# A change to a kernel

A Trainium2 kernel in raw Bass. Each change is traced through the code before it is run; then its result is given, and at the end why.

## The inputs

From the reference program:

~~~python
D_MODEL = 1024
BATCH = 1
SEQ = 1024
DEPTH = 2
CTX_LEN = 256
GRID_W = 64
HEAD_DIM = 64
ROPE_BASE = 10000.0
EPS = 1e-6
NEG_INF = -1e30
ATTN_SCALE = HEAD_DIM ** -0.5
Q_BLOCK = 128
N_EVEN = (DEPTH + 1) // 2
N_ODD = DEPTH // 2
A_HEADS = 8
A_KV_HEADS = 2
A_GROUP = A_HEADS // A_KV_HEADS
WINDOW = 128
A_WIDTH = A_HEADS * HEAD_DIM
B_HEADS = 4
B_VDIM = 2 * HEAD_DIM
B_WIDTH = B_HEADS * B_VDIM
EVEN_SPLITS = (A_WIDTH, A_KV_HEADS * HEAD_DIM, A_KV_HEADS * HEAD_DIM, A_WIDTH,
               B_HEADS * 2 * HEAD_DIM, B_HEADS * 2 * HEAD_DIM, B_WIDTH, B_WIDTH)
EVEN_IN = sum(EVEN_SPLITS)
G_HEADS = 4
G_DK = (D_MODEL // 2) // G_HEADS
G_DV = D_MODEL // G_HEADS
G_RANK = 16
G_TAU = 16.0
G_CHUNK = 64
ODD_SPLITS = (G_HEADS * G_DK, G_HEADS * G_DK, G_HEADS * G_DV, G_HEADS * G_DV, G_RANK, G_RANK)
ODD_IN = sum(ODD_SPLITS)
DEPTH_2 = 1
CHUNK = 64
N_META = 16
POOL_GROUPS = 4
POOL_WINDOWS = (2, 4, 8, 16)
POOL_WIDTH = D_MODEL // 4
CONV_WIDTH = D_MODEL // 4
def setup_inputs(seed=0):
    out = dict(first_inputs(seed))
    for name, value in second_inputs(seed + 1).items():
        if name != "x":
            out[name + "_2"] = value
    return out
def setup_inputs(seed=0):
    import zlib
    import numpy as np
    out = dict(_drawn_inputs(seed))
    spreads = {}
    factors = {'a_q_norm': 8.0,
     'a_k_norm': 8.0,
     'a_sink': 8.0,
     'b_q_norm': 4.919,
     'b_k_norm': 5.105,
     'b_lambda_q1': 44.842,
     'b_lambda_k1': 4.551,
     'b_lambda_q2': 3.817,
     'b_lambda_k2': 2.972,
     'b_subln': 3.238,
     'gla_ba_f': 3.615,
     'gla_ba_b': 3.732,
     'norm1_g_2': 3.06,
     'pool_b_2': 23.271,
     'conv_b_2': 17.583,
     'conv_ln_g_2': 17.068,
     'conv_ln_b_2': 29.606,
     'router_g_b_2': 17.62,
     'router_e_b_2': 41.978,
     'final_g_2': 8.013,
     'norm2_g_2': 6.32}
    for name, (base, spread) in spreads.items():
        noise = np.random.default_rng([zlib.crc32(name.encode()), seed]).standard_normal(out[name].shape)
        drawn = base * np.exp(spread * noise) if base else spread * noise
        out[name] = jnp.asarray(drawn.astype(out[name].dtype))
    for name, factor in factors.items():
        out[name] = (out[name] * factor).astype(out[name].dtype)
    return out
~~~

## The kernel

This version passes the check below. Parts that the changes do not touch are left out, as marked.

~~~python
from contextlib import ExitStack
import itertools
import numpy as np
import concourse.bass as bass
from concourse import mybir
F32 = mybir.dt.float32
F32R = mybir.dt.float32r
BF16 = mybir.dt.bfloat16
ALU = mybir.AluOpType
ACT = mybir.ActivationFunctionType
AX = mybir.AxisListType.X
P = 128
D = 1024
KD = D // P
T = 1024
CTX = 256
META = 16
# ... lines 18 to 24 left out
SCALE = HD ** -0.5
# ... lines 26 to 30 left out
NTT = T // P
# ... lines 32 to 40 left out
        self.X = sb("residual", [P, KD, META + NT1])
# ... lines 42 to 50 left out
def shape_constants():
# ... lines 52 to 65 left out
    tok = np.arange(T)
# ... lines 67 to 100 left out
ROUTE_WIDTHS = [("before", P), ("tile_end", 7), ("tile_at", 16), ("spare_off", 16), ("tile_no", 15), ("bound", NTILE + 1), ("column", P),
                ("token_hi", 2 * NTT), ("token_lo", 1), ("order", 4)]
# ... lines 103 to 108 left out
    at, n = {}, 0
    for name, w in widths:
        at[name] = (n, w)
# ... lines 112 to 116 left out
def col(tile, at, name, j=None, w=1):
    o, width = at[name]
# ... lines 119 to 123 left out
        self.eng, self.sem, self.n = eng, sem, 0
# ... lines 125 to 128 left out
def phase(nc, ctx):
    mine = []
    def sb(name, shape, dt=F32):
        return ctx.enter_context(nc.sbuf_tensor(f"{name}_{nc_tag(nc)}", shape, dt))
    def ps(name, shape, dt=F32):
        return ctx.enter_context(nc.psum_tensor(f"{name}_{nc_tag(nc)}", shape, dt))
    def sem(name):
        if not name.startswith("gp_"):
            mine.append(ctx.enter_context(nc.semaphore(f"{name}_{nc_tag(nc)}")))
            return mine[-1]
        return nc.alloc_semaphore(f"{name}_{nc_tag(nc)}")
# ... lines 140 to 147 left out
    return sb, ps, sem
TAGS = {"n": 0, "used": []}
def load_exp_ln(nc):
    nc.scalar.preload_act_table_set("natural_log_exp_and_others")
# ... lines 152 to 163 left out
def setup_phase(nc, E, dram):
    with ExitStack() as ctx:
        sb, ps, sem = phase(nc, ctx)
# ... lines 167 to 191 left out
        def _(eng):
# ... lines 193 to 195 left out
            eng.activation(sg[:], col(E.par, PARAM_AT, "cond"), ACT.Exp, scale=-1.0).then_inc(asteps, 1)
# ... lines 197 to 202 left out
            for i in range(KD):
                if i == KD - 1:
                    eng.wait_ge(rows_done, 1)
                    eng.activation(rows[:, 0:2 * 512], rows_p[:, 0:2, :].rearrange("p b n -> p (b n)"),
                                   ACT.Copy).then_inc(rows_ready, 1)
# ... lines 208 to 283 left out
def gemm_phase(nc, E, wts, jobs, feed, adaln=None, decay_rows=None, spill=None, restore=None, sums=False, branch=None):
    with ExitStack() as ctx:
        sb, ps, sem = phase(nc, ctx)
# ... lines 287 to 463 left out
        def _(eng):
            def round_w(w):
                if w >= wts.loaded:
                    eng.wait_ge(w_in[w % NSTG], 16 * (w // NSTG + 1 - (w % NSTG < wts.loaded)))
                eng.activation(whi[:, w % 2, :], stage[:, w % NSTG, :], ACT.Copy).then_inc(w_hi, 1)
# ... lines 469 to 478 left out
            def out_high(i, t, src):
# ... lines 480 to 482 left out
                eng.activation(outb[:, turn[i] % 2, 0, off:off + n].bitcast(F32R), src, ACT.Copy).then_inc(out_hi, 1)
            def roots(i):
                for t, (off, n) in enumerate(jobs[i].tiles):
# ... lines 486 to 489 left out
                    eng.activation(rs[:, 0:n], aux[0][:, 0:n], ACT.Ln, scale=1.0 / HD, bias=E.eps[:]).then_inc(ms_ready, 1)
                    eng.wait_ge(ms_ready, r + 1)
                    eng.activation(rs[:, 0:n], rs[:, 0:n], ACT.Exp, scale=-0.5).then_inc(rs_ready, 1)
# ... lines 493 to 499 left out
            def mean_root(t):
                off, n = feed.tiles[t]
                eng.wait_ge(ss_done, t + 1)
                eng.activation(rstd(off, n), acc[1][:, t, 0:n], ACT.Ln, scale=1.0 / D, bias=E.eps[:]).then_inc(mean_ready, 1)
                eng.wait_ge(mean_ready, t + 1)
                eng.activation(rstd(off, n), rstd(off, n), ACT.Exp, scale=-0.5).then_inc(rstd_ready, 1)
            def operand_high(i):
# ... lines 507 to 514 left out
                if shift is None:
                    eng.activation(dst, x, ACT.Copy).then_inc(fed_hi, 1)
# ... lines 517 to 544 left out
            for i, j in enumerate(jobs):
                if sums and i >= 1:
                    squares(i - 1)
                if adaln is not None and i == 2:
                    eng.wait_ge(cond_in, 16)
                    eng.activation(ring[:], cond[:], ACT.Exp, scale=-1.0).then_inc(cond_exp, 1)
# ... lines 551 to 558 left out
                for t, (off, n) in enumerate(j.tiles):
# ... lines 560 to 571 left out
                    elif j.kind == "pool":
# ... lines 573 to 575 left out
                        eng.activation(work[:, j.a.f, META + off:META + off + n], src, ACT.Copy).then_inc(free[i % NA], 1)
# ... lines 577 to 579 left out
                    elif j.kind == "rope":
# ... lines 581 to 586 left out
                        eng.activation(xg[:, off:off + n], src, ACT.Copy, scale=j.a.gain).then_inc(free[i % NA], 1)
# ... lines 588 to 591 left out
                    elif j.kind == "gate" and j.a.last:
                        eng.wait_ge(gated, 4 * j.a.f + 2 + t + 1)
                        eng.activation(halves(j.a.hi[:, j.a.f, off:off + n]), merged(t, n), ACT.Copy).then_inc(m_hi, 1)
# ... lines 595 to 598 left out
                if branch is not None and i == 34:
# ... lines 600 to 604 left out
                    eng.activation(work[:, 2, META:META + T], work[:, 2, META:META + T], ACT.Exp, scale=-0.5).then_inc(root_ready, 1)
# ... lines 606 to 610 left out
                if j.kind == "decay":
# ... lines 612 to 614 left out
                    eng.activation(fa[:], fa[:], ACT.Exp, scale=-1.0).then_inc(f_act, 1)
# ... lines 616 to 626 left out
        def _(eng):
# ... lines 628 to 744 left out
            def difference(j, half):
                g, rows, inv = 2 * j + half, slice(64 * half, 64 * half + 64), col(E.con, CONST_AT, "invcnt")
                diff, win, x = work[rows, 6, 0:L2], work[rows, 2 + g, META:], work[rows, j, META:]
                if j and half == 0:
                    eng.wait_ge(pool_done, 1)
                chain(eng.scalar_tensor_tensor(diff, win, 1.0 / 2 ** (g + 1), x, ALU.mult, ALU.subtract))
                chain(eng.tensor_tensor(diff[:, 0:META], win[:, 0:META], inv[rows, META * j:META * j + META], ALU.mult))
                chain(eng.tensor_tensor(diff[:, 0:META], diff[:, 0:META], x[:, 0:META], ALU.subtract))
# ... lines 753 to 893 left out
        def _(eng):
# ... lines 895 to 952 left out
            for i, j in enumerate(jobs):
# ... lines 954 to 962 left out
                if i >= lead:
# ... lines 964 to 967 left out
                    while pending:
# ... lines 969 to 971 left out
            while pending:
                rope_aux(*pending.pop(0))
class Unit:
    def __init__(self, side, q0, blocks, masks=(), rows=1):
        self.side, self.q0, self.blocks, self.masks, self.rows = side, q0, blocks * rows, dict(masks), rows
        blocks = self.blocks
        self.at, n = [], 0
        for _, w in blocks:
            self.at.append(n)
            n += w
        self.width = n
        self.segs = []
        for at, (tok, w) in zip(self.at, blocks):
            last = self.segs[-1] if self.segs else None
            if last and last[1] + last[2] == tok and last[0] // 512 == (at + w - 1) // 512:
                self.segs[-1] = (last[0], last[1], last[2] + w)
            else:
                self.segs.append((at, tok, w))
class Chunk:
    def __init__(self, q, k, v, gate, out, units, sinks=None, frow=None, vcols=None):
        self.q, self.k, self.v, self.gate, self.out, self.units = q, k, v, gate, out, units
        self.sinks, self.frow, self.vcols = sinks, frow, vcols
class ChunkInputs:
# ... lines 995 to 1002 left out
    def loads(self, ch, c):
        s, n = c % 2, []
        for a in range(2):
            for half in range(2):
                rows = slice(64 * half, 64 * half + 64)
                n.append((self.qs[rows, s, a, :].bitcast(F32), ch.q[a][half], self.qk_in[s]))
                n.append((self.kh[rows, s, a, :].bitcast(F32), ch.k[a][0], self.qk_in[s]))
                n.append((self.kl[rows, s, a, :].bitcast(F32), ch.k[a][1], self.qk_in[s]))
# ... lines 1011 to 1015 left out
def attention_phase(nc, E, NT, chunks, mode, inputs, restore=()):
    diff, fox, sink = mode == "diff", mode == "fox", mode == "sink"
    with ExitStack() as ctx:
        sb, ps, sem = phase(nc, ctx)
        WMAX = max(u.width for c in chunks for u in c.units)
# ... lines 1021 to 1025 left out
        oT = sb("o_t", [P, 2, NT])
        pr = sb("probs", [P, 4, WMAX])
        if diff:
            wd = sb("diff_w", [P, 2, WMAX])
        pT = sb("probs_t", [P, 2, WMAX if WMAX % P == 0 else (WMAX // P + 1) * P])
        on = sb("o_n", [P, 4, 2, P])
        osq = sb("o_sq", [P, P])
        st = sb("stats", [P, 4, 3, 2])
        un = sb("unit_stats", [P, 4, 4, 2])
        SBK = -(-WMAX // 512)
        SB1 = SBK if diff else 2
        NTB = 2 if SBK + SB1 < 6 else 1
        NOB = 8 - SBK - SB1 - NTB
        S = [ps("scores0", [P, SBK * 512]), ps("scores1", [P, SB1 * 512])]
        TB = [ps(f"transposed{i}", [P, 512]) for i in range(NTB)]
        OB = [ps(f"outputs{i}", [P, 512]) for i in range(NOB)]
        (scored, maxed, exped, sinked, w_ready, t_done, pv_done, on_ready, out_ready, rows_in, steps) = (
            sem(n) for n in ("scored", "max_ready", "exp_ready", "sink_ready", "diff_ready", "transposed",
                             "pv_done", "o_n_ready", "out_ready", "gp_rows_loaded", "dve_steps"))
        o_read = sem("o_read")
        copied = [sem(f"transposed_copied{i}") for i in range(NTB)]
        ss_ready, ms_ready, root_ready = sem("o_square_ready"), sem("o_mean_ready"), sem("o_root_ready")
        stored = [sem(f"gp_stored{i}") for i in range(2)]
        subln_ready, half_squared = sem("sub_norm_ready"), sem("half_squared")
        restored = sem("residual_restored")
        load_exp_ln(nc)
        block = ctx.enter_context(nc.Block())
        units = [(c, u) for c, ch in enumerate(chunks) for u in ch.units]
        NU = len(units)
        s_of, s_last = [], []
        for q in range(NU * (2 if diff else 1)):
            wide = units[q // 2 if diff else q][1].width > SB1 * 512
            s_of.append(0 if wide or q == 0 else 1 - s_of[-1])
            same = [p for p in range(q) if s_of[p] == s_of[q]]
            s_last.append(same[-1] if same else None)
        per = 2 if diff else 1
        per_out = 1 if diff else 2
        dv = P if diff else HD
        first_unit = [sum(len(ch.units) for ch in chunks[:c]) for c in range(NC + 1)]
        outs_before = [n // per_out for n in first_unit]
        NO = NU // per_out
# ... lines 1067 to 1077 left out
        for c in range(NC):
            for g in range(NG):
                values_at[0 if c == 0 else first_unit[c] - NG + g].append((c, g))
# ... lines 1081 to 1091 left out
        def by_vector(g):
            return not diff and g % 2 == 1
        @block.sync
        def _(eng):
            def load(dst, x, loaded):
                eng.dma_start(dst, x).then_inc(loaded, 16)
            for c, ch in enumerate(chunks):
# ... lines 1099 to 1105 left out
                if c >= 2:
                    eng.wait_ge(out_ready, outs_before[c - 1])
# ... lines 1108 to 1115 left out
        def _(eng):
            def gated(m):
                c, u = units[m]
                g = o_group_no[m]
                eng.wait_ge(copied[g % NTB], g // NTB + 1)
# ... lines 1121 to 1124 left out
                eng.tensor_tensor(o, o, gate[:, c % 2, u.q0:u.q0 + n], ALU.mult).then_inc(out_ready, 1)
            def store(c):
                for m in range(outs_before[c], outs_before[c + 1]):
                    gated(m)
                eng.wait_ge(out_ready, outs_before[c + 1])
# ... lines 1130 to 1147 left out
        def softmaxes(i):
            return [(2 * i + a, a) for a in range(2)] if diff else [(i, units[i][1].side)]
        def part_of(u, h):
            w = u.width // u.rows
            return slice(w * h, w * h + w)
        def copy_group(eng, copy, i, g):
# ... lines 1154 to 1157 left out
            T1 = TB[group_no[i, g] % NTB]
# ... lines 1159 to 1164 left out
            ins.then_inc(copied[group_no[i, g] % NTB], 1)
        @block.scalar
        def _(eng):
            def copy(out, in_):
                return eng.activation(out, in_, ACT.Copy)
            def exps(i, n):
                c, u = units[i]
                for q, a in softmaxes(i)[n:n + 1]:
                    eng.wait_ge(maxed, q + 1)
                    if diff and i >= 2:
                        eng.wait_ge(w_ready, i - 1)
                    if not diff and i >= 4:
                        eng.wait_ge(t_done, group_no[i - 4, len(groups[i - 4]) - 1] + 1)
                    for h in range(u.rows):
                        at = part_of(u, h)
                        ins = eng.activation(pr[:, q % 4, at], S[s_of[q]][:, at], ACT.Exp, bias=st[:, q % 4, 1, h:h + 1],
                                             scale=SCALE, accum_out=st[:, q % 4, 2, h:h + 1])
# ... lines 1182 to 1185 left out
            def root(i):
# ... lines 1187 to 1199 left out
                eng.activation(r, r, ACT.Ln, scale=1.0 / P, bias=E.eps[:]).then_inc(ms_ready, 1)
                eng.wait_ge(ms_ready, i + 1)
                eng.activation(r, r, ACT.Exp, scale=-0.5).then_inc(root_ready, 1)
            def output_copy(m):
# ... lines 1204 to 1211 left out
                eng.activation(oT[:, c % 2, u.q0:u.q0 + n], TB[g % NTB][:, 0:n], ACT.Copy,
                               scale=E.subln[:]).then_inc(copied[g % NTB], 1)
# ... lines 1214 to 1235 left out
        def _(eng):
            chain = Chain(eng, steps)
            def maxes(i, n):
                u = units[i][1]
                for q, a in softmaxes(i)[n:n + 1]:
# ... lines 1241 to 1245 left out
                    s = S[s_of[q]][:, 0:u.width].rearrange("p (h w) -> p h w", h=u.rows)
# ... lines 1247 to 1264 left out
            def output(m):
# ... lines 1266 to 1269 left out
                for h in range(units[i][1].rows):
                    ins = eng.tensor_scalar(on[:, m % 4, h, :], OB[m % NOB][:, P * h:P * h + P], un[:, i % 4, 2, h:h + 1],
# ... lines 1272 to 1279 left out
            def values(c, g):
# ... lines 1281 to 1284 left out
                T1 = TB[number % NTB]
# ... lines 1286 to 1295 left out
                ins.then_inc(copied[number % NTB], 1)
            if diff:
# ... lines 1298 to 1300 left out
            for i in range(NU + 1):
# ... lines 1302 to 1309 left out
                if diff and i + 1 < NU:
# ... lines 1311 to 1316 left out
                if diff:
# ... lines 1318 to 1320 left out
                if diff and j >= 1:
                    normalise(j - 1)
            if diff:
# ... lines 1324 to 1327 left out
        def _(eng):
            def scores(i, n):
# ... lines 1330 to 1332 left out
                if fox and i == first_unit[c]:
                    eng.wait_ge(rows_in, 128 * (c + 1))
                for q, a in softmaxes(i)[n:n + 1]:
                    if s_last[q] is not None:
                        eng.wait_ge(exped, s_last[q] + 1)
                    s, sl, ka = S[s_of[q]], c % 2, a % NK
                    second = q2 if fox else qs
                    masks = {u.at[b]: m for b, m in u.masks.items()}
                    for at, tok, w in u.segs:
                        q0 = u.q0 + P * (at * u.rows // u.width)
                        qcols = slice(q0, q0 + P)
                        inside = [(p0, m) for p0, m in masks.items() if at <= p0 < at + w]
                        eng.matmul(s[:, at:at + w], qs[:, sl, a, qcols], kh[:, sl, ka, tok:tok + w],
                                   start=True, stop=False)
                        for p0, (m0, mw) in inside:
                            eng.matmul(s[:, p0:p0 + mw], E.mask[:, 0:P], E.mask[:, m0:m0 + mw], start=False,
                                       stop=False, skip_group_check=True)
                        mmi = eng.matmul(s[:, at:at + w], second[:, sl, a, qcols], kl[:, sl, ka, tok:tok + w],
                                         start=False, stop=True)
                    mmi.then_inc(scored, 1)
            def transpose_group(number, parts):
                if number >= NTB:
                    eng.wait_ge(copied[number % NTB], number // NTB)
                for dst, src in parts:
                    ins = eng.transpose(dst, src, col(E.con, CONST_AT, "ident"))
                ins.then_inc(t_done, 1)
            def values(c, g):
                eng.wait_ge(v_in, 16 * (c + 1))
                number = v_group_no[c, g]
                T1 = TB[number % NTB]
                parts = []
                for b in range(4 * g, min(4 * g + 4, NB)):
                    w = min(P, NT - b * P)
                    parts.append((T1[0:w, (b - 4 * g) * P:(b - 4 * g + 1) * P], vraw[:, b * P:b * P + w]))
                transpose_group(number, parts)
            def weights_t(i, g):
                u = units[i][1]
                src = wd[:, i % 2, :] if diff else pr[:, i % 4, :]
                if g == 0:
                    if diff:
# ... lines 1373 to 1376 left out
                T1 = TB[group_no[i, g] % NTB]
# ... lines 1378 to 1380 left out
            def pv(i, g):
# ... lines 1382 to 1385 left out
                vc = 0 if diff else chunks[c].vcols[u.side]
                if g == 0 and i == first_unit[c]:
                    for vg in range(NG):
                        number = v_group_no[c, vg]
                        eng.wait_ge(copied[number % NTB], number // NTB + 1)
                eng.wait_ge(copied[n % NTB], n // NTB + 1)
                if g == 0 and m >= NOB:
                    eng.wait_ge(o_read, m - NOB + 1)
                nb = len(u.blocks)
                for b in groups[i][g]:
                    tok, w = u.blocks[b]
                    h, n = divmod(b, nb // u.rows)
                    ins = eng.matmul(OB[m % NOB][:, P * h:P * h + P], pT[0:w, i % 2, b * P:(b + 1) * P],
                                     v[0:w, c % 2, tok // P, vc:vc + dv], start=n == 0, stop=n == nb // u.rows - 1,
                                     skip_group_check=True)
                if g == len(groups[i]) - 1:
                    ins.then_inc(pv_done, 1)
            def output_t(m):
                eng.wait_ge(on_ready if diff else o_read, m + 1)
                transpose_group(o_group_no[m], [(TB[o_group_no[m] % NTB][:, P * h:P * h + P], on[:, m % 4, h, :])
                                                for h in range(units[m][1].rows)])
            for n in range(per):
                scores(0, n)
            for i in range(NU + 1):
                j = i - 1
                G = len(groups[j]) if j >= 0 else 0
                if j >= 0:
# ... lines 1413 to 1415 left out
                    if not diff and j >= 1:
                        for g in range(1, len(groups[j - 1])):
                            pv(j - 1, g)
                if i + 1 < NU:
                    scores(i + 1, 0)
                if G > 1:
                    weights_t(j, 1)
                if diff and i + 1 < NU:
                    scores(i + 1, 1)
# ... lines 1425 to 1431 left out
                if diff:
                    for g in range(1, G):
                        pv(j, g)
            if not diff:
# ... lines 1436 to 1439 left out
class Wide:
    def __init__(self, chunk, pair, side, qh, ql, blocks, pieces, out, gate=None, frow=None, sinks=None):
        self.chunk, self.pair, self.side, self.qh, self.ql = chunk, pair, side, qh, ql
        self.blocks, self.pieces, self.out, self.gate, self.frow, self.sinks = blocks, pieces, out, gate, frow, sinks
def wide_attention_phase(nc, E, NT, units, keys, values, sink, consts, into=None, ahead=(), early={}):
    with ExitStack() as ctx:
        sb, ps, sem = phase(nc, ctx)
# ... lines 1447 to 1466 left out
        SP = [ps(f"scores{i}", [P, 512]) for i in range(3)]
        ST = [ps(f"scores_t{i}", [P, 512]) for i in range(2)]
        O = [ps(f"outputs{i}", [P, 512]) for i in range(2)]
        TR = ps("transposed", [P, 512])
        (pre_done, max_done, es_in, es_ready, rows_ready, t_done, t_copied, st_done, exped, pv_done, ln_ready, root_ready,
         o_read, out_ready, v_in, keys_set, q_set, ones_set, nsc_ready, sel_in, sel_ready, cleared, steps) = (sem(n) for n in (
             "pre_scores_done", "max_done", "sink_in", "sink_exp_ready", "rows_ready", "transposed", "transposed_copied",
             "scores_t_done", "exp_ready", "pv_done", "log_sum_ready", "recip_ready", "o_read", "out_ready",
# ... lines 1475 to 1479 left out
        load_exp_ln(nc)
# ... lines 1481 to 1484 left out
        last_of_pair = {u.pair: n for n, u in enumerate(units)}
        first_of_pair = {u.pair: n for n, u in reversed(list(enumerate(units)))}
        NG = -(-NB // 4)
        values_at = {n: [] for n in range(NU)}
        for p in range(1, NV):
            for g in range(NG):
                values_at[first_of_pair[p] - NG + g].append((p, g))
# ... lines 1492 to 1524 left out
        def _(eng):
# ... lines 1526 to 1555 left out
            def load_gate(n):
                if n >= 3:
                    eng.wait_ge(out_ready, n - 2)
# ... lines 1559 to 1568 left out
            for c in range(1, NCK):
                at.setdefault(last_of_chunk[c - CS] + 1 if c >= CS else 0, []).append((load_keys, c))
            for p in range(1, NV):
                at.setdefault(first_of_pair[p - 1], []).append((load_values, p))
# ... lines 1573 to 1588 left out
        def _(eng):
# ... lines 1590 to 1596 left out
            for n, u in enumerate(units):
                eng.wait_ge(out_ready, n + 1)
# ... lines 1599 to 1603 left out
        def _(eng):
            def exps(n, b):
                q = blocks_before[n] + b
                tok, w, c0, _, _ = units[n].blocks[b]
# ... lines 1608 to 1610 left out
                eng.activation(pT[0:w, q % 3, c0:512], ST[q % 2][0:w, c0:512], ACT.Exp, scale=SCALE).then_inc(exped, 1)
            def root(n):
# ... lines 1613 to 1619 left out
                eng.activation(r, r, ACT.Exp, scale=-1.0).then_inc(root_ready, 1)
            def output_high(n):
                u, (rows, _) = units[n], rows_of(n)
                eng.wait_ge(o_read, n + 1)
                eng.activation(halves(into[0][rows, u.out[0], u.out[1]]), fout[n % 2][rows], ACT.Copy).then_inc(o_hi, 1)
# ... lines 1625 to 1627 left out
            def copy_rows(n):
                eng.wait_ge(t_done, t_no["rows", n] + 1)
                eng.activation(q2[64:64 + R, n % QS, :], TR[0:R, :], ACT.Copy).then_inc(t_copied, 1)
# ... lines 1631 to 1650 left out
        def _(eng):
# ... lines 1652 to 1679 left out
            def output(n):
                s = n % 3
                eng.wait_ge(root_ready, n + 1)
                if fox:
                    rows, _ = rows_of(n)
                    if n >= 2:
                        eng.wait_ge(out_ready, n - 1)
# ... lines 1687 to 1695 left out
                eng.tensor_tensor(o, o, gate[:, s, :], ALU.mult).then_inc(out_ready, 1)
            def output_low(n):
# ... lines 1698 to 1700 left out
                eng.tensor_tensor(lo, fout[n % 2][rows], hi.bitcast(F32), ALU.subtract).then_inc(out_ready, 1)
# ... lines 1702 to 1760 left out
        def _(eng):
# ... lines 1762 to 1772 left out
            def pre(n, i):
# ... lines 1774 to 1787 left out
                for at, m0, mw in masks:
                    eng.matmul(s[:, at - k0:at - k0 + mw], E.mask[:, 0:P], E.mask[:, m0:m0 + mw], start=False, stop=False,
                               skip_group_check=True)
# ... lines 1791 to 1797 left out
            def scores_t(n, b):
                u, q = units[n], blocks_before[n] + b
                tok, w, c0, m0, mw = u.blocks[b]
# ... lines 1801 to 1806 left out
                if m0 is not None:
# ... lines 1808 to 1810 left out
                    else:
                        eng.matmul(s[:, c0:c0 + mw], E.mask[:, 0:P], E.mask[:, m0:m0 + mw], start=False, stop=False,
                                   skip_group_check=True)
                eng.matmul(s[:, c0:512], kl[:, c, tok:tok + P], q2[:, n % QS, c0:512], start=False, stop=True).then_inc(st_done, 1)
# ... lines 1815 to 1818 left out
            def pv(n, b):
                u, q = units[n], blocks_before[n] + b
                tok, w, c0, _, _ = u.blocks[b]
# ... lines 1822 to 1824 left out
                eng.matmul(O[n % 2][:, c0:512], v1[0:w, u.pair % VS, u.side, tok // P, :], pT[0:w, q % 3, c0:512],
                           start=fox and b == 0, stop=b == len(u.blocks) - 1, skip_group_check=True).then_inc(pv_done, 1)
# ... lines 1827 to 1837 left out
            for n, u in enumerate(units):
                B = len(u.blocks)
                if n == first_of_pair[u.pair]:
                    eng.wait_ge(t_copied, t_no["v", u.pair, NG - 1] + 1)
# ... lines 1842 to 1855 left out
def gla_phase(nc, E, dram):
    with ExitStack() as ctx:
        sb, ps, sem = phase(nc, ctx)
# ... lines 1859 to 1920 left out
        def _(eng):
# ... lines 1922 to 1930 left out
            def exps(g):
# ... lines 1932 to 1936 left out
                eng.activation(CUM[:, 0:T], CUM[:, 0:T], ACT.Exp, scale=-ISC).then_inc(e_done, 1)
            def copy_group(h, i):
# ... lines 1939 to 1943 left out
                else:
# ... lines 1945 to 1948 left out
                    ins = eng.activation(K2T[:, d, 4 * j:4 * j + nb, :].rearrange("p b f -> p (b f)"), TR[:, 0:nb * P], ACT.Copy)
                ins.then_inc(t_copied, 1)
            def out(h, p):
# ... lines 1952 to 1955 left out
                eng.activation(OX[:, h % 2, :, p * P:(p + 1) * P],
                               OPB[n % 2][:, 0:256].rearrange("p (e c) -> p e c", e=2), ACT.Copy).then_inc(o_copied, 1)
# ... lines 1958 to 1964 left out
            def root(h, t):
# ... lines 1966 to 1968 left out
                eng.activation(rs[:], Z[:, t, :], ACT.Ln, scale=1.0 / GDV, bias=E.eps[:]).then_inc(ms_ready, 1)
                eng.wait_ge(ms_ready, 2 * h + t + 1)
                eng.activation(rs[:], rs[:], ACT.Exp, scale=-0.5).then_inc(rs_done, 1)
# ... lines 1972 to 2138 left out
        def _(eng):
# ... lines 2140 to 2174 left out
            def att(h, p):
# ... lines 2176 to 2182 left out
                for d in range(2):
                    eng.matmul(a[:, P * d:P * d + P], KD[:, s, d, p * P:(p + 1) * P], QQ[:, s, d, p, 0:3:2, :],
                               start=True, stop=True, skip_group_check=True)
                    rows, cols = slice(GC * d, GC * d + GC), slice(GC + GC * d, GC + GC * d + GC)
                    ins = eng.matmul(a[rows, cols], KC[:, s, d, p, :], QQ[:, s, d, p, 2 - 2 * d, :],
                                     start=True, stop=True, skip_group_check=True)
                ins.then_inc(att_done, 1)
            def o(h, p):
# ... lines 2191 to 2194 left out
                for e in range(2):
                    acc, es = OPB[n % 2][:, P * e:P * e + P], slice(P * e, P * e + P)
                    eng.matmul(acc, v[:, s, p, es], ATS[:, n % 2, :], start=True, stop=False, skip_group_check=True)
                    for d in range(2):
                        pos = p if d == 0 else NX - 1 - p
                        ins = eng.matmul(acc, ST[:, d, pos, es], QQ[:, s, d, p, d:d + 2, :], start=False, stop=d == 1,
                                         skip_group_check=True)
# ... lines 2202 to 2241 left out
def moe_phase(nc, E, dram):
    with ExitStack() as ctx:
        sb, ps, sem = phase(nc, ctx)
# ... lines 2245 to 2251 left out
        ht = sb("h_tokens", [P, NTT, D])
        fgain = sb("final_rows", [P, D])
        rows_of += [fgain[:]]
# ... lines 2255 to 2263 left out
        ss, rstd, fss, frs = (sb(n, [P, NTT]) for n in ("sum_sq", "rstd", "final_sum_sq", "final_rstd"))
# ... lines 2265 to 2282 left out
        TX, YP = ps("slots_t", [P, D]), ps("expert_out", [P, D])
        UP, HT = [ps(f"expert_up{i}", [P, 512]) for i in range(2)], ps("hidden_t", [P, 512])
# ... lines 2285 to 2295 left out
        u_hi, u_lo, h_t, silu_done, h_ready, h_hi, h_lo, y_ready = (sem(n) for n in (
            "slots_hi_ready", "slots_lo_ready", "hidden_t_done", "silu_done", "hidden_ready", "hidden_hi_ready",
            "hidden_lo_ready", "expert_out_ready"))
        slots_cleared, fgain_in = sem("slots_cleared"), sem("final_gain_loaded")
        xs_in, y_out = [sem(f"gp_slots_loaded{i}") for i in range(2)], [sem(f"gp_expert_stored{i}") for i in range(2)]
        y_in = [sem(f"expert_rows_loaded{i}") for i in range(3)]
        comb_done, f_sq, f_ms, f_rs, out_ready, steps = (sem(n) for n in (
            "combined", "final_squared", "final_mean", "final_rstd_ready", "out_ready", "dve_steps"))
        load_exp_ln(nc)
        block = ctx.enter_context(nc.Block())
        units, first_up, first_down = [], {}, {}
        for j in range(NTILE + 1):
            if j < NTILE:
                first_up[j] = len(units)
                units += [(j, i) for i in range(4)]
            if j >= 1:
                first_down[j - 1] = len(units)
# ... lines 2313 to 2322 left out
        def _(eng):
# ... lines 2324 to 2326 left out
            for n, (j, i) in enumerate(units):
                if n == NS - 1:
# ... lines 2329 to 2333 left out
                    eng.dma_start(fgain[:], dram["final_row"].to_broadcast([P, D])).then_inc(fgain_in, 16)
# ... lines 2335 to 2350 left out
                eng.wait_ge(y_out[b], 16 * ((NTILE - b + 1) // 2))
            for t in range(3):
                expert_rows(t)
            for t in range(NTT):
                if t + 3 < NTT:
                    eng.wait_ge(comb_done, t + 1)
                    expert_rows(t + 3)
                eng.wait_ge(out_ready, t + 1)
                eng.dma_start(dram["y"][P * t:P * t + P, :], ht[:, t, :]).then_inc(E.y_stored, 16)
            eng.wait_ge(E.y_stored, 16 * NTT)
        @block.gpsimd
        def _(eng):
            def slots_in(j):
                if j >= 2:
                    eng.wait_ge(t_done, NTT + j - 1)
                eng.indirect_dma_start(
# ... lines 2367 to 2382 left out
            slots_in(1)
            for j in range(NTILE + 2):
                if j + 2 < NTILE:
                    slots_in(j + 2)
                if j == 2:
                    eng.wait_ge(inverse_ready, 2)
                if j >= 2:
                    expert_out(j - 2)
        @block.scalar
        def _(eng):
            def round_w(n):
                eng.wait_ge(w_in[n % NS], 16 * (n // NS + 1))
                if n >= R:
                    eng.wait_ge(used, n - R + 1)
                i = units[n][1]
                if i < 4:
                    for q in range(2):
                        c = slice(512 * q, 512 * q + 512)
                        ins = eng.activation(whi[:, n % R, c], stage[:, n % NS, c], ACT.Copy, scale=gain_of(2 * i + q))
                else:
                    ins = eng.activation(whi[:, n % R, :], stage[:, n % NS, :], ACT.Copy)
                ins.then_inc(w_hi, 1)
            def slots_hi(j):
                eng.wait_ge(t_done, NTT + j + 1)
                eng.activation(uhi[:, j % 2, :], TX[:], ACT.Copy).then_inc(u_hi, 1)
            for t in range(NTT):
# ... lines 2409 to 2411 left out
                eng.activation(uhi[:, t % 2, :], ht[:, t, :], ACT.Square, accum_out=ss[:, t:t + 1]).then_inc(squared, 1)
            eng.wait_ge(squared, NTT)
            eng.activation(rstd[:], ss[:], ACT.Ln, scale=1.0 / D, bias=E.eps[:]).then_inc(ms_ready, 1)
            eng.wait_ge(ms_ready, 1)
            eng.activation(rstd[:], rstd[:], ACT.Exp, scale=-0.5).then_inc(rs_ready, 1)
            def half(h):
                eng.wait_ge(half_done, h + 1)
                eng.activation(lgt[:, 512 * h:512 * h + 512], LGT[h][0:20, :], ACT.Copy).then_inc(half_copied, 1)
            def scaled(t):
                if t >= NU_ROWS:
                    eng.wait_ge(u_stored[t % NU_ROWS], 16 * (t // NU_ROWS))
                eng.activation(rows_of[t % NU_ROWS], ht[:, t, :], ACT.Copy, scale=rstd[:, t:t + 1]).then_inc(u_ready, 1)
# ... lines 2424 to 2440 left out
            for j in range(NTILE + 2):
                if j >= 2:
# ... lines 2443 to 2445 left out
                    eng.activation(yt[:, j % 2, :], YP[:], ACT.Copy).then_inc(y_ready, 1)
                for n in ahead.get(j, [])[0:3]:
                    round_w(n)
                if 1 <= j <= NTILE:
                    eng.wait_ge(h_t, j)
                    eng.activation(hhi[:, (j - 1) % 2, :], HT[:, 0:EH], ACT.Copy).then_inc(h_hi, 1)
# ... lines 2452 to 2454 left out
                        eng.wait_ge(h_ready, j - 1)
                    eng.activation(silu[:, j % 2, :], UP[j % 2][:, 0:EH], ACT.Silu).then_inc(silu_done, 1)
                for n in ahead.get(j, [])[3:4]:
                    round_w(n)
                if j + 1 < NTILE:
                    slots_hi(j + 1)
                for n in ahead.get(j, [])[4:]:
                    round_w(n)
            for t in range(NTT):
                eng.wait_ge(comb_done, t + 1)
                eng.activation(stage[:, 0, :], ht[:, t, :], ACT.Square, accum_out=fss[:, t:t + 1]).then_inc(f_sq, 1)
                eng.wait_ge(f_sq, t + 1)
                eng.activation(frs[:, t:t + 1], fss[:, t:t + 1], ACT.Ln, scale=1.0 / D, bias=E.eps[:]).then_inc(f_ms, 1)
                eng.wait_ge(f_ms, t + 1)
                eng.activation(frs[:, t:t + 1], frs[:, t:t + 1], ACT.Exp, scale=-0.5).then_inc(f_rs, 1)
        @block.vector
        def _(eng):
            chain = Chain(eng, steps)
            def split_w(n):
                eng.wait_ge(w_hi, n + 1)
                i = units[n][1]
                if i < 4:
                    for q in range(2):
# ... lines 2478 to 2495 left out
            for t in range(NTT):
                eng.wait_ge(t_done, t + 1)
                eng.tensor_copy(ht[:, t, :], TF[t % 2][:]).then_inc(copied, 1)
# ... lines 2499 to 2505 left out
            chain(eng.tensor_copy(before_b[:], col(rc, ROUTE_AT, "before")))
# ... lines 2507 to 2559 left out
            def wide(x, n):
                return x.unsqueeze(2).to_broadcast([P, 2 * NTT, n])
            at = sl[:].rearrange("p r t -> p (r t)")
            chain(eng.tensor_tensor(ge, wide(at, NTILE + 1),
# ... lines 2564 to 2567 left out
            eng.tensor_tensor(col_hot, wide(column[:], P), col(rc, ROUTE_AT, "column").unsqueeze(1).to_broadcast([P, 2 * NTT, P]),
                              ALU.is_equal).then_inc(places_ready, 1)
            chain(eng.tensor_tensor(sel_t, ge[:, :, 0:NTILE], ge[:, :, 1:NTILE + 1], ALU.subtract))
            eng.tensor_tensor(tok_at[:, :, 0:NTILE], sel_t, wide(col(rc, ROUTE_AT, "token_hi"), NTILE), ALU.mult).then_inc(places_ready, 1)
# ... lines 2572 to 2602 left out
            def combine(t):
                eng.wait_ge(y_in[t % 3], 16 * (t // 3 + 1))
                chain(eng.scalar_tensor_tensor(ht[:, t, :], yg[:, t % 3, 0, :], cw[:, 0, t:t + 1], ht[:, t, :], ALU.mult, ALU.add))
                eng.scalar_tensor_tensor(ht[:, t, :], yg[:, t % 3, 1, :], cw[:, 1, t:t + 1], ht[:, t, :],
                                         ALU.mult, ALU.add).then_inc(comb_done, 1)
            combine(0)
            eng.wait_ge(fgain_in, 16)
            for t in range(NTT):
                if t + 1 < NTT:
                    combine(t + 1)
                eng.wait_ge(f_rs, t + 1)
                eng.scalar_tensor_tensor(ht[:, t, :], ht[:, t, :], frs[:, t:t + 1], fgain[:], ALU.mult, ALU.mult).then_inc(out_ready, 1)
        @block.tensor
        def _(eng):
            ident, ones = (col(E.con, CONST_AT, n) for n in ("ident", "ones"))
            def tokens_t(t):
                if t >= 2:
                    eng.wait_ge(copied, t - 1)
                for k in range(KD):
                    mm = eng.transpose(TF[t % 2][:, P * k:P * k + P], E.X[:, k, X0 + P * t:X0 + P * t + P], ident)
# ... lines 2623 to 2649 left out
            for s in range(NTT):
                mm = eng.matmul(POS[:, NE * s:NE * NTT], before_b[:] if s == 0 else ones_b[:], rows[:, 0:NE * (NTT - s)],
                                start=s == 0, stop=s == NTT - 1, skip_group_check=True)
# ... lines 2653 to 2709 left out
def build(nc, d):
    TAGS.update(n=0, used=[])
    with ExitStack() as ctx:
        def sb(name, shape, dt=F32):
            return ctx.enter_context(nc.sbuf_tensor(name, shape, dt))
# ... lines 2715 to 2722 left out
        def split_tiles(c, width):
            return [c.enter_context(nc.sbuf_tensor(f"act_{n}_{nc_tag(nc)}", [P, KD, width], F32R)) for n in ("hi", "lo")]
# ... lines 2725 to 2756 left out
        with ExitStack() as c:
# ... lines 2758 to 2761 left out
            for f in range(26):
# ... lines 2763 to 2766 left out
                elif f == 5 or 18 <= f < 22: kind[f] = ("store", dict(func=ACT.Copy))
# ... lines 2768 to 2783 left out
        units = []
        for g in range(2):
            for i in range(10):
# ... lines 2787 to 2789 left out
                wide = [(tok, w, 0, turned[masks[n][0]] if n in masks else None, P) for n, (tok, w) in enumerate(blocks)]
                pieces = []
                for h in range(4):
                    if band:
                        pieces.append((h, 0, band[0][0], band[-1][0] + P, [(band[n][0], m0, mw) for n, (m0, mw) in masks.items()]))
                    pieces.append((h, 1 if band else 0, T, NT1, []))
                def four(x):
                    return [x[c, :, P * i:P * i + P].rearrange("(a p) n -> p a n", a=2) for c in range(2)]
                units.append(Wide(g, 0, g, four(R1[2 * g:2 * g + 2, 0]), four(R1[2 * g:2 * g + 2, 1]), wide, pieces,
# ... lines 2799 to 2802 left out
        with ExitStack() as c:
# ... lines 2804 to 2808 left out
            attention_phase(nc, E, NT1, chunks, "diff", inputs,
                            restore=((E.X[:, :, X0:X0 + NT1], d["x0"]), (E.X[:, :, 0:META], d["meta"])))
        with ExitStack() as c:
# ... lines 2812 to 2816 left out
            for f in range(25):
                jobs.append(Job(f, 0, KD, (hi, lo, 0), XT if f < 4 or 16 <= f < 24 else TILES1, "store",
                                func=ACT.Silu if 16 <= f < 24 else ACT.Copy, out=P2[f]))
# ... lines 2820 to 2825 left out
        with ExitStack() as c:
# ... lines 2827 to 2835 left out
            for n, f in enumerate(order):
                if f == 18:
                    jobs.append(Job(n, 0, KD, (hi, lo, 0), TILES2, "decay"))
                    continue
                if f < 2:
                    jobs.append(Job(n, 0, KD, (hi, lo, 0), TILES2, "pool", f=f))
                    continue
                if 2 <= f < 6:
                    kind, func = ("conv_v", ACT.Copy) if f < 4 else ("conv_g", ACT.Sigmoid)
                    jobs.append(Job(n, 0, KD, (hi, lo, 0), TILES2, kind, func=func, f=f % 2))
                    continue
                if 6 <= f < 14:
                    jobs.append(Job(n, 0, KD, (hi, lo, 0), TILES3 if f < 10 else TILES2, "split", out=R3[f - 6]))
                    continue
                out = P3[f] if f < 19 else G3[f - 19]
                func = ACT.Sigmoid if f >= 19 else ACT.Copy
                jobs.append(Job(n, 0, KD, (hi, lo, 0), TILES3 if f >= 19 else TILES2, "store", func=func, out=out))
            gemm_phase(nc, E, wts, jobs, feed, decay_rows=FR, branch=dict(pool_w=d["pool_w"], out=BR))
        units = []
        for h in range(8):
            c, a = divmod(h, 2)
            for w in range(2):
                t0 = META + 512 * w
                blocks = []
                for b in range(4 * w + 5):
# ... lines 2861 to 2863 left out
                    blocks.append((P * b, min(P, L2 - P * b), c0, m0, min(2 * P - m0, 512 - c0) if near else 0))
                pieces = []
                for j in range(4):
                    end = t0 + P * (j + 1)
                    for pc, k0 in enumerate(range(0, end, 512)):
# ... lines 2869 to 2871 left out
                        pieces.append((j, pc, k0, k1, masks))
                q = [x[:, t0:t0 + 512] for x in head(R3[c], a)]
                units.append(Wide(h, c, a, q[:1], q[1:], blocks, pieces, (4 + c, slice(512 * w, 512 * w + 512)),
                                  frow=FR[0, h, :, t0:t0 + 512]))
        with ExitStack() as c:
# ... lines 2877 to 2885 left out
            for f in range(KD):
                for b, (k0, k1) in enumerate(((0, 2), (2, 4), (4, 8))):
                    jobs.append(Job(f, k0, k1, (hi, lo, k0), XT, "gate", f=f, first=b == 0, last=b == 2,
# ... lines 2889 to 2959 left out
def kernel(**inputs):
# ... lines 2961 to 2970 left out
    y = r.results[0]["y_dram"]
    return _np.ascontiguousarray(y).reshape(1, T, D)
~~~

## The check

Each version is built for the chip and then run in the instruction-level simulator with its race detector on. The run must end, and the outputs must be finite and agree with the reference within bounds. A version can fail by a data race, a semaphore race, a deadlock, NaN or inf, wrong values, a read of memory that it has not written, or a refusal by the build. The simulator fills memory that was never written with NaN and refuses most reads of bytes that still belong to an earlier tile.

## Change 1, to the kernel above

~~~diff
--- before.py
+++ after.py
@@ -1032,13 +1032,18 @@
         osq = sb("o_sq", [P, P])
         st = sb("stats", [P, 4, 3, 2])
         un = sb("unit_stats", [P, 4, 4, 2])
-        SBK = -(-WMAX // 512)
-        SB1 = SBK if diff else 2
-        NTB = 2 if SBK + SB1 < 6 else 1
-        NOB = 8 - SBK - SB1 - NTB
-        S = [ps("scores0", [P, SBK * 512]), ps("scores1", [P, SB1 * 512])]
+        NTB, NOB = 2, 2
+        pair = ps("scores", [P, 2 * WMAX])
+        S = [pair[:, 0:WMAX], pair[:, WMAX:2 * WMAX]]
         TB = [ps(f"transposed{i}", [P, 512]) for i in range(NTB)]
-        OB = [ps(f"outputs{i}", [P, 512]) for i in range(NOB)]
+        results = ps("outputs", [P, NOB * 256])
+        OB = [results[:, 256 * i:256 * i + 256] for i in range(NOB)]
+        def segments(u, base):
+            for at, tok, w in u.segs:
+                while w:
+                    n = min(w, 512 - (base + at) % 512)
+                    yield at, tok, n
+                    at, tok, w = at + n, tok + n, w - n
         (scored, maxed, exped, sinked, w_ready, t_done, pv_done, on_ready, out_ready, rows_in, steps) = (
             sem(n) for n in ("scored", "max_ready", "exp_ready", "sink_ready", "diff_ready", "transposed",
                              "pv_done", "o_n_ready", "out_ready", "gp_rows_loaded", "dve_steps"))
@@ -1054,8 +1059,7 @@
         NU = len(units)
         s_of, s_last = [], []
         for q in range(NU * (2 if diff else 1)):
-            wide = units[q // 2 if diff else q][1].width > SB1 * 512
-            s_of.append(0 if wide or q == 0 else 1 - s_of[-1])
+            s_of.append(q % 2)
             same = [p for p in range(q) if s_of[p] == s_of[q]]
             s_last.append(same[-1] if same else None)
         per = 2 if diff else 1
@@ -1338,17 +1342,18 @@
                     s, sl, ka = S[s_of[q]], c % 2, a % NK
                     second = q2 if fox else qs
                     masks = {u.at[b]: m for b, m in u.masks.items()}
-                    for at, tok, w in u.segs:
+                    for at, tok, w in segments(u, WMAX * s_of[q]):
                         q0 = u.q0 + P * (at * u.rows // u.width)
                         qcols = slice(q0, q0 + P)
                         inside = [(p0, m) for p0, m in masks.items() if at <= p0 < at + w]
                         eng.matmul(s[:, at:at + w], qs[:, sl, a, qcols], kh[:, sl, ka, tok:tok + w],
-                                   start=True, stop=False)
+                                   start=True, stop=False,
+                                   skip_group_check=True)
                         for p0, (m0, mw) in inside:
                             eng.matmul(s[:, p0:p0 + mw], E.mask[:, 0:P], E.mask[:, m0:m0 + mw], start=False,
                                        stop=False, skip_group_check=True)
                         mmi = eng.matmul(s[:, at:at + w], second[:, sl, a, qcols], kl[:, sl, ka, tok:tok + w],
-                                         start=False, stop=True)
+                                         start=False, stop=True, skip_group_check=True)
                     mmi.then_inc(scored, 1)
             def transpose_group(number, parts):
                 if number >= NTB:
~~~

### Trace

1. The diff by hunk.
 - Hunk 1 replaces the two score tensors, each padded to whole banks, by one tensor `pair` of `2 * WMAX` fp32 columns cut into two halves. It fixes `NTB, NOB = 2, 2`, packs both output accumulators into one `results` tensor of 512 columns, and adds the generator `segments`.
 - Hunk 2 sets `s_of` to `q % 2`.
 - Hunk 3 makes `scores` iterate over `segments(u, WMAX * s_of[q])` and adds `skip_group_check=True` to two matmuls.
 - No semaphore wait or increment is added. The modulus of `copied` and the depth used by the `o_read` wait change with `NTB` and `NOB`.

2. Sizes. The printed call is `attention_phase(nc, E, NT1, chunks, "diff", inputs, ...)`. The line that forms its units is left out. The printed pieces `(h, ..., T, NT1, [])` put context keys after the 1024 tokens, and `CTX = 256`, so a full row is 1280 wide and WMAX is taken as 1280.
 - Before: SBK = 3, SB1 = 3, NTB = 1, NOB = 1, which is eight banks.
 - After: `pair` is 2560 * 4 = 10240 bytes, exactly five banks; TB takes two; `results` is 512 * 4 = 2048 bytes, one bank. The total is eight banks of 2 KiB.
 Space closes with nothing left over.

3. Placement, with `pair` starting on a bank. S[0] holds columns 0..1279: banks 0, 1 and the first half of bank 2. S[1] holds 1280..2559: the second half of bank 2, then banks 3 and 4. The two halves therefore share bank 2, on all 128 partitions and so in every quadrant. Before the change no bank held both.

4. Does a matmul cross a bank? For base 0 and a segment (0, tok, 512), `n = min(512, 512 - 0)` is 512. For base 1280, (1280 + 0) % 512 = 256, so the first piece is 256 columns, ending at 1536, a bank edge; the second piece is 256 columns in bank 3. The segment at 512 gives 1792 % 512 = 256, so it also splits into 256 and 256. The last segment at 1024 with width 256 starts at 2304 % 512 = 256 and ends at 2560. Token and column advance together in `at + n, tok + n, w - n`. Every piece stays inside one bank.

5. Does `start=True` destroy a neighbour's partial sum? It clears the written bits of the whole bank, by the Trainium skill's page on PSUM, but not the data. Each piece issues its starting product, any masks and its stopping product before the next piece starts, and matmuls complete in program order. Bank 2 therefore never has two open score groups. In `results`, pv(m) starts after the previous accumulation has issued its last product, so a cleared bit finds a finished sum. The values survive.

6. Is `s_of` unchanged? The old width test compared with SB1 * 512 = 1536, which 1280 does not exceed, so the old rule alternated 0, 1, 0, 1. `q % 2` gives the same sequence, and `s_last[q]` is q - 2 for q >= 2 and None for 0 and 1.

7. Does NTB = 2 break the counts? `transpose_group` waits `copied[number % NTB]` for `number // NTB`. Number 2 waits for one copy of slot 0; number 3 waits for one copy of slot 1. Readers wait for `number // NTB + 1`. Successive increments of one slot are separated by this wait and by the transpose between them, even where scalar and vector both copy. The waits at the head of `copy_group` are left out, so nothing is concluded about pT there. The printed counts are consistent.

8. First trips of the score loop. `for n in range(per): scores(0, n)` issues q = 0, then q = 1. For q = 1, `if s_last[q] is not None` is false, so TensorE waits for no reader. Once q = 0 ends, `mmi.then_inc(scored, 1)` makes its scores available for `maxes(0, 0)` on VectorE. Its operand is `S[s_of[q]][:, 0:u.width]`, columns 0..1279, including half of bank 2. Meanwhile TensorE's first piece for q = 1 writes columns 1280..1535, the other half of bank 2. Is there a wait between them? The only score-buffer wait in `scores` is on `exped` for `s_last`, and it is absent here. The wait lines at the start of `maxes` are left out, but holding q = 0's maximum until q = 1 is scored would undo only this one trip; the next trips must be tested too.

9. A middle trip, q = 2. TensorE waits `exped >= 1`, the exponential of q = 0. ScalarE, having finished q = 0, proceeds to q = 1 under `eng.wait_ge(maxed, q + 1)`. That exponential reads S[1] from column 1280, in bank 2. TensorE's q = 2 writes S[0] including 1024..1279, also bank 2. Nothing printed makes q = 2 wait for `exped >= 2`. The same holds for q = 3 against the reads of q = 2, and so on for the full rows. Disjoint columns do not help: the skill's PSUM page says two engines in the same bank and quadrant collide whatever the address, and that the hardware neither stalls nor arbitrates.

10. The outputs. OB[0] and OB[1] are columns 0..255 and 256..511 of one bank. `pv` waits `o_read >= m - NOB + 1` only when m >= 2. For m = 1 there is no `o_read` wait, while `output(0)` reads `OB[m % NOB][:, P * h:P * h + P]` on VectorE. For m = 2 the wait is o_read >= 1, which leaves `output(1)` free to read during pv(2). Before, with NOB = 1, pv(1) waited for o_read >= 1. This is a second shared bank whose TensorE write and VectorE read lack an ordering wait on the printed lines.

11. Operands. S and OB are now slices rather than tensors; their later uses only slice and rearrange, and `P * h + P` reaches 256 for two rows, inside 256 columns. No unwritten score is read, because the pieces tile each segment exactly.

12. Weighing. Arithmetic, space, accumulation bits and slot counts hold. The fault is bank sharing: TensorE writes one half of bank 2 while VectorE or ScalarE reads the other, with waits covering only the same half, and the output bank repeats the pattern. The score conflict comes first, at q = 1 against the maxima of q = 0, or at the latest at q = 2 against the exponential of q = 1. Values would probably be right if only overlapping bytes counted, which is the remaining doubt. The forecast is an unordered PSUM bank conflict.

Verdict before the run: it fails with a data race (chance of passing: 17 in 100).

### Result

The version failed with a data race.

~~~text
PsumBankConflict: PSUM bank conflict (core 0): DVE READ(scores_155) and the earlier PE WRITE(scores_155) both use PSUM bank 2, partitions 0-31, and nothing orders them: the earlier instruction is PE instruction #2786 and engine DVE is only synchronized with PE instructions through #2784.
Prior Instruction I-8400 :  PE Matmult out=[dt.float32@scores_155_set+1280:[[2560, 128], [1, 256]]] in=[dt.float32r@k_lo_85_set+1280:[[5120, 128], [1, 256]], dt.float32r@q_stack_85_set+1280:[[5120, 128], [1, 128]]] start_tensor_calc=False stop_tensor_calc=True tile_size=(128, 128) tile_position=(0, 0) 
Current Instruction I-7498 : DVE TensorReduce wait:S[scored_159]>=1 out=[dt.float32@stats_153_set:[[24, 128], [1, 1]]] in=[dt.float32@scores_155_set:[[2560, 128], [1280, 1], [1, 1280]]] op=AluOpType.max axis=AxisListType.X  update:S[dve_steps_169]++1
~~~

## Trying a fix

Step 8 found it: bank 2 of scores_155, PE writing column 1280 onward (stop product, I-8400) while the DVE maximum I-7498 waits only for scored_159 >= 1. Steps 9 and 10 name the siblings. The repair tried here orders TensorE behind the previous readers.

~~~diff
--- before.py
+++ after.py
@@ -1338,6 +1338,6 @@
                     eng.wait_ge(rows_in, 128 * (c + 1))
                 for q, a in softmaxes(i)[n:n + 1]:
-                    if s_last[q] is not None:
-                        eng.wait_ge(exped, s_last[q] + 1)
+                    if q:
+                        eng.wait_ge(exped, q)
                     s, sl, ka = S[s_of[q]], c % 2, a % NK
                     second = q2 if fox else qs
@@ -1395,6 +1395,6 @@
                         eng.wait_ge(copied[number % NTB], number // NTB + 1)
                 eng.wait_ge(copied[n % NTB], n // NTB + 1)
-                if g == 0 and m >= NOB:
-                    eng.wait_ge(o_read, m - NOB + 1)
+                if g == 0 and m >= 1:
+                    eng.wait_ge(o_read, m)
                 nb = len(u.blocks)
                 for b in groups[i][g]:
~~~

Softmax q waits for its own scores and the scores of q + 1 now wait for its exponential, so bank 2 always changes hands by semaphore. The o_read count is the one NOB = 1 gave. The new risk is a deadlock: scores(i + 1, 1) precedes later transposes and now needs exps(i + 1, 0), whose place in ScalarE's left-out loop is likely, but not surely, before the copies of those transposes. Chance of passing: 66 in 100.

The patched version passed the check.

The run shows that with both new waits in place the detector finds no unordered access and no deadlock follows, the risk the forecast saw in left-out lines; the patched version was not run on a chip. The fault is cured with more order than needed: pieces outside bank 2 wait too, which gives up scoring q + 1 during the softmax of q. The layout stays, but the second output slot no longer lets `pv` run ahead of `o_read`. The `o_read` hunk was not tested alone.

## Why change 1 failed

The deciding rule is the message's, and the Trainium skill's PSUM page agrees: TensorE writing and VectorE reading one bank and quadrant at once collide even at different columns, raising an error and mostly corrupting the read. Before the change each score buffer had three whole banks, so a wait per buffer was enough. A chip would be harmed whenever the accesses overlap in time.

The trace in hindsight. Step 8 decided it, with the bank placement of step 3. Step 2 took the width 1280 from inference, and the message confirms it. Step 8 left open the unseen opening lines of `maxes`; the wait `scored>=1` settles that. The first run stopped before step 9's later trips and step 10's output bank, so it reports neither; the left-out placement of `output_t`, which waits `on_ready`, could order part of the latter. The patched version orders both by a wait, without showing whether the output bank raced.

To carry over. When padded PSUM buffers are packed into one tensor, compute which bank each boundary falls in and check that waits order the accesses of any two of TensorE, VectorE and ScalarE to a shared bank in the same 32-partition quadrant, even at disjoint columns and even where both only read.
